# A change to a kernel

A Trainium2 kernel in raw Bass. Each change is traced through the code before it is run; then its result is given, and at the end why.

## The inputs

From the reference program:

~~~python
D_MODEL = 1024
BATCH = 1
SEQ = 512
DEPTH = 2
MIX_WIDTH = D_MODEL
GDN_HEADS = 4
GDN_DK = D_MODEL // 8
GDN_DV = D_MODEL // 8
GDN_CONV = 4
GDN_CHUNK = 64
GDN_QK = GDN_HEADS * GDN_DK
GDN_V = GDN_HEADS * GDN_DV
SC_WIDTH = D_MODEL // 4
SC_CONV = 3
DIFF_HEADS = 4
DIFF_DV = D_MODEL // 16
DIFF_DQK = DIFF_DV // 2
DIFF_QK = DIFF_HEADS * 2 * DIFF_DQK
DIFF_V = DIFF_HEADS * DIFF_DV
ATTN_BLOCK = 128
REL_BUCKETS = 32
REL_MAX_DIST = 128
PEER_HEADS = 8
PEER_KEYS = 128
PEER_EXPERTS = PEER_KEYS * PEER_KEYS
PEER_TOPK = 16
PEER_DKEY = D_MODEL // 4
PEER_BLOCK = 128
EPS = 1e-6
IN_SPLITS = (GDN_QK, GDN_QK, GDN_V, GDN_V, GDN_HEADS, GDN_HEADS,
             SC_WIDTH, SC_WIDTH, SC_WIDTH,
             DIFF_QK, DIFF_QK, DIFF_V)
IN_WIDTH = 2 * GDN_QK + 2 * GDN_V + 2 * GDN_HEADS + 3 * SC_WIDTH + 2 * DIFF_QK + DIFF_V
kernel_name = 'hybrid_gdn_shortconv_diffattn_peer'
_drawn_inputs = setup_inputs
def setup_inputs(seed: int = 0) -> dict:
    key = jax.random.key(seed)
    ks = jax.random.split(key, 20)
    f32 = jnp.float32
    def nrm(k, shape, scale):
        return jax.random.normal(k, shape, f32) * scale
    dt = jnp.exp(jax.random.uniform(ks[6], (DEPTH, GDN_HEADS), f32, math.log(1e-3), math.log(1e-1)))
    return {
        'x': nrm(ks[0], (BATCH, SEQ, D_MODEL), 1.0),
        'rel_bias': nrm(ks[1], (REL_BUCKETS, DIFF_HEADS), 0.5),
        'attn_norm': 1.0 + nrm(ks[2], (DEPTH, D_MODEL), 0.02),
        'w_in': nrm(ks[3], (DEPTH, D_MODEL, IN_WIDTH), D_MODEL ** -0.5),
        'gdn_conv': nrm(ks[4], (DEPTH, GDN_CONV, 2 * GDN_QK + GDN_V), GDN_CONV ** -0.5),
        'gdn_a_log': jnp.log(jax.random.uniform(ks[5], (DEPTH, GDN_HEADS), f32, 1.0, 16.0)),
        'gdn_dt_bias': dt + jnp.log(-jnp.expm1(-dt)),
        'gdn_out_norm': 1.0 + nrm(ks[7], (DEPTH, GDN_DV), 0.02),
        'sc_conv': nrm(ks[8], (DEPTH, SC_CONV, SC_WIDTH), SC_CONV ** -0.5),
        'diff_q_norm': 1.0 + nrm(ks[9], (DEPTH, DIFF_DQK), 0.02),
        'diff_k_norm': 1.0 + nrm(ks[10], (DEPTH, DIFF_DQK), 0.02),
        'diff_lambda': nrm(ks[11], (DEPTH, 4, DIFF_DQK), 0.1),
        'diff_subln': 1.0 + nrm(ks[12], (DEPTH, DIFF_DV), 0.02),
        'w_out': nrm(ks[13], (DEPTH, MIX_WIDTH, D_MODEL), MIX_WIDTH ** -0.5),
        'ffn_norm': 1.0 + nrm(ks[14], (DEPTH, D_MODEL), 0.02),
        'peer_wq': nrm(ks[15], (DEPTH, D_MODEL, PEER_HEADS * PEER_DKEY), D_MODEL ** -0.5),
        'peer_keys': nrm(ks[16], (DEPTH, PEER_HEADS, 2, PEER_KEYS, PEER_DKEY // 2), (PEER_DKEY // 2) ** -0.5),
        'peer_u': nrm(ks[17], (DEPTH, PEER_EXPERTS, D_MODEL), D_MODEL ** -0.5),
        'peer_v': nrm(ks[18], (DEPTH, PEER_EXPERTS, D_MODEL), 0.25),
    }
def setup_inputs(seed=0):
    import zlib
    import numpy as np
    out = dict(_drawn_inputs(seed))
    spreads = {}
    factors = {'gdn_out_norm': 3.085, 'diff_q_norm': 3.234, 'diff_k_norm': 3.213, 'diff_subln': 3.407}
    for name, (base, spread) in spreads.items():
        noise = np.random.default_rng([zlib.crc32(name.encode()), seed]).standard_normal(out[name].shape)
        drawn = base * np.exp(spread * noise) if base else spread * noise
        out[name] = jnp.asarray(drawn.astype(out[name].dtype))
    for name, factor in factors.items():
        out[name] = (out[name] * factor).astype(out[name].dtype)
    return out
~~~

## The kernel

This version passes the check below. Parts that the changes do not touch are left out, as marked.

~~~python
import math
from contextlib import ExitStack
import concourse.bass as bass
import numpy as np
from concourse import mybir
P = 128
D = 1024
SEQ = 512
DEPTH = 2
TILES = SEQ // P
PAIRS = DEPTH * TILES
KC = D // P
EPS = 1e-6
GH = 4
TAPS = 4
SC_TAPS = 3
IN_W = 3592
C_Z, C_B, C_A, C_SC, C_DQ, C_DV = 1536, 2048, 2052, 2056, 2824, 3336
BLK = IN_W // 8
BUCKETS = 32
MASK_ROW = BUCKETS
ROWS_OH = 64
MASKED = -1e30
GW = 1024
STRIP = 512
STRIP_IN = 640
EXPERTS = 16384
TOPK = 16
PH = 8
K = PH * TOPK
UNIT = 4
HALF = K // 2
NV = HALF // UNIT
SLOTS = 18
LEVELS = 7
WSLOTS = 4
PG, PA, P_CW, P_SW, P_ON, P_QG, P_SUB, P_NA, P_DT, P_LAM = 0, 1024, 1032, 1080, 1086, 1214, 1278, 1342, 1346, 1350
P_W = 1351
MODE = ("solo", "follow") + ("lead", "follow") * 3
FRONT = {0: (0,), 2: (2, 3), 4: (4, 5), 6: (6, 7)}
BACK = {0: (1,)}
TAILS = {t: (t,) for t in range(PAIRS)}
def front_of(t):
    return FRONT.get(t, ())
def back_of(t):
    return BACK.get(t, ())
WIDE = 2
PIECES = 4
def blocks_of(g):
    return range(WIDE * g, WIDE * g + WIDE)
def banks_of(kind, g, who):
    return [f"{kind}{b}.{k}" for k in who for b in blocks_of(g)]
# ... lines 53 to 81 left out
BANKS = 4
WEIGHTS = [(t, kind, g, who) for t in range(PAIRS) for kind, g, who in weights_of(t)]
FIRST_ITEM = {(kind, g, k): PIECES * i for i, (t, kind, g, who) in enumerate(WEIGHTS) for k in who}
PRODUCT = {banks_of(kind, g, who)[-1]: PIECES * i + PIECES for i, (t, kind, g, who) in enumerate(WEIGHTS)}
ALL_BANKS = [n for t in range(PAIRS) for n in order_of_banks(t)]
BANK = {n: (i % BANKS, i // BANKS + 1) for i, n in enumerate(ALL_BANKS)}
FULL = {}
# ... lines 89 to 92 left out
TIMES = {"mx_ready": LEVELS, "eg_ready": 3, "gate_arg": 2, "g_ready": 2, "lg_ready": 8, "exp_ready": 8, "attn_ready": 4,
         "gates_arg": 2, "gates_exp": 2, "gelu_ready": 2, "gated": 2, "coef_ready": 2, "idx_ready": 2, "idxR_ready": 2}
def nth(name, k, i=1):
    return TIMES.get(name, 1) * k + i
SELECT = ""
PLAN = {
# ... lines 99 to 122 left out
ORDER = schedule()
ROWS = [(kind, k, n) for t in ORDER for _, kind, k, n, _ in ORDER[t] for _ in range({"U": 1, "V": UNIT}.get(kind, 0))]
QUARTER = P // UNIT
WBUFS = 12
AHEAD = 2
def build(nc, x, rel_bias, attn_norm, w_in, gdn_conv, gdn_a_log, gdn_dt_bias, gdn_out_norm, sc_conv, diff_q_norm,
# ... lines 129 to 131 left out
    ALU = mybir.AluOpType
    ACT = mybir.ActivationFunctionType
    AX = mybir.AxisListType.X
    ctx = ExitStack()
    with ctx:
        def sb(name, cols, dt=f32):
            return ctx.enter_context(nc.sbuf_tensor(name, [P, cols], dt))
        def sem(name):
            return ctx.enter_context(nc.semaphore(name))
        hbuf = sb("hbuf", TILES * D)
        ring = sb("ring", SLOTS * D)
        par1, lam2, taps, sctaps, keys_in = ring[:, 0:P_W], ring[:, 2368:2624], ring[:, 2688:4224], ring[:, 4224:4480], ring[:, 4480:8576]
# ... lines 144 to 148 left out
        par = sb("par", P_W)
        state = sb("state", GH * P)
        strip = sb("strip", 4 * STRIP)
        keyT = sb("keyT", 2 * SEQ)
        vcache = sb("vcache", TILES * 256)
        ident = sb("ident", P)
        triu = sb("triu", P)
# ... lines 156 to 164 left out
        work = [ctx.enter_context(nc.psum_tensor(f"work{b}", [P, 512], f32)) for b in range(BANKS)]
        accs = ctx.enter_context(nc.psum_tensor("accs", [P, D], f32))
        n2U = ctx.enter_context(nc.psum_tensor("n2U", [P, D], f32))
        acc = [accs[:, 512 * c:512 * c + 512] for c in range(2)]
        idle = acc + [n2U[:, 512 * c:512 * c + 512] for c in range(2)]
        S = {n: sem(n) for n in (
# ... lines 171 to 174 left out
            "lg_ready", "exp_ready", "attn_ready", "yd_ready", "acc_read", "gb_sig",
            "dve_chain", "par_loaded", "keys_loaded", "gates_arg", "gates_exp", "gelu_ready", "gated", "coef_ready")}
        full = [sem(f"bank_full{b}") for b in range(BANKS)]
        free = [sem(f"bank_free{b}") for b in range(BANKS)]
# ... lines 179 to 181 left out
        w_used = sem("w_used")
        act_end, pe_end, step_go, dve_drained, drained_tick = sem("act_end"), sem("pe_end"), sem("step_go"), sem("dve_drained"), sem("pool_tick")
        out_done, out_ready = sem("out_done"), sem("out_ready")
        pro_load, pro_bias, pro_misc, pro_pool, pro_dve, pro_pe, pro_scr, pro_done = (sem(n) for n in (
            "pro_load", "pro_bias", "pro_misc", "pro_pool", "pro_dve", "pro_pe", "pro_scr", "pro_done"))
        pro_key, pro_keyT, pro_act, pro_exp, pro_lam = (sem(n) for n in ("pro_key", "pro_keyT", "pro_act", "pro_exp", "pro_lam"))
        pro_strip, pro_gain, pro_taps, pro_rest = sem("pro_strip"), sem("pro_gain"), sem("pro_taps"), sem("pro_rest")
        pro_chain, met, pro_ffn = sem("pro_chain"), sem("steps_met"), sem("pro_ffn")
        def v3(ap, b, c):
            return ap.rearrange("p (b c) -> p b c", b=b, c=c)
        def rep(ap, axis, n):
            s = list(ap.shape)
            return ap.unsqueeze(axis).to_broadcast(s[:axis] + [n] + s[axis:])
        def layer(j):
            return j // TILES
        def cut(ap, size, i):
            return ap[:, i * size:(i + 1) * size]
# ... lines 199 to 208 left out
        def best_of(k):
            return raw(k)[:, 2816:2944]
# ... lines 211 to 223 left out
        def wslot(i, n):
            s = (i % WSLOTS) * 2048
            return wring[:, s:s + KC // PIECES * n].rearrange("p (k n) -> p k n", k=KC // PIECES)
        def steps(step):
            for t in range(PAIRS):
                step(t)
            step(PAIRS)
        def raw(k):
            return (proj, projB)[k % 2]
        def n2(k):
            return n2A
        def mixed(k, kc):
            return nT[:, kc * P:(kc + 1) * P]
        def normed(k, kc):
            return nT[:, kc * P:(kc + 1) * P]
        def par_of(l):
            return (par[:], par1)[l]
        def halves(ap, c):
            return ap[:, HALF * c:HALF * c + HALF].rearrange("p (j q) -> p q j", q=UNIT)
        def quarter(i):
            return slice(QUARTER * i, QUARTER * i + QUARTER)
        def columns(c, o):
            return slice(HALF * c + NV * o, HALF * c + NV * o + NV)
        def row_count(row):
            return 16 * (row // SLOTS + 1)
        def keys_wide(k):
            return P * (k % TILES + 1)
        block = ctx.enter_context(nc.Block())
        @block.sync
        def _(sp):
            h3, x3 = hbuf[:].rearrange("p (t d) -> p t d", t=TILES), x[0].rearrange("(t p) d -> p t d", p=P)
            sp.dma_start(h3[:, 0:1], x3[:, 0:1]).then_inc(pro_load, 16)
            sp.dma_start(par[:, PA:PA + KC], attn_norm[0].rearrange("(k p) -> p k", p=P), allow_slow_non_contiguous=True).then_inc(pro_gain, 16)
            sp.dma_start(bucket_of[0:ROWS_OH], bucket_onehot).then_inc(pro_bias, 16)
            sp.dma_start(bias_of[0:BUCKETS], rel_bias).then_inc(pro_bias, 16)
            def tables():
                sp.wait_ge(pro_act, 8)
                for h in range(4):
                    sp.dma_start(strip_scr[h][:, 0:STRIP_IN], keys_out[:, h * GW:h * GW + STRIP_IN]).then_inc(pro_scr, 16)
                sp.wait_ge(pro_scr, 16 * 4)
                for h in range(4):
                    src = strip_scr[h].rearrange("p n -> (p n)")[127:127 + P * (GW - 1)].rearrange("(p n) -> p n", n=GW - 1)[:, 0:STRIP]
                    sp.dma_start(strip[:, h * STRIP:(h + 1) * STRIP], src).then_inc(pro_strip, 16)
                sp.wait_ge(pro_done, 1)
                sp.wait_ge(pro_ffn, 32)
                sp.dma_start(par_scr[1], par1).then_inc(pro_scr, 16)
                sp.wait_ge(pro_keyT, 8)
                for l in range(DEPTH):
                    sp.dma_start(keys_scr[l], keys_out[:, 2048 * l:2048 * l + 2048]).then_inc(pro_scr, 16)
            for i in range(PIECES * len(WEIGHTS)):
                t, kind, g, who = WEIGHTS[i // PIECES]
                k0 = KC // PIECES * (i % PIECES)
                if i == 16:
                    sp.dma_start(v3(keys_in, 32, P), peer_keys.rearrange("l h p n d -> n (l h p) d")).then_inc(pro_key, 16)
                    sp.dma_start(h3[:, 1:TILES], x3[:, 1:TILES]).then_inc(pro_rest, 16)
                if i == 20:
                    tables()
                if i >= WSLOTS:
                    sp.wait_ge(w_used, i - WSLOTS + 1)
                src, n = {"pj": (w_in_d, WIDE * BLK), "op": (w_out_d, WIDE * 512), "wq": (wq_d, WIDE * 512)}[kind]
                sp.dma_start(wslot(i, n), src[layer(who[0]):layer(who[0]) + 1, :, k0:k0 + KC // PIECES, n * g:n * g + n].rearrange("o p k n -> p (o k) n")
                             ).then_inc(wrow[i % WSLOTS], 16)
            out_d = out[0].rearrange("(t p) d -> p t d", p=P)
            sp.wait_ge(out_ready, 1)
            sp.dma_start(out_d[:, 0:TILES - 1], h3[:, 0:TILES - 1]).then_inc(out_done, 16)
            sp.wait_ge(out_ready, 2)
            sp.dma_start(out_d[:, TILES - 1:TILES], h3[:, TILES - 1:TILES]).then_inc(out_done, 16)
            sp.wait_ge(out_done, 32)
        @block.gpsimd
        def _(pool):
            n = [0]
            def link(ins):
                n[0] += 1
                ins.then_inc(pro_pool, 1)
                pool.wait_ge(pro_pool, n[0])
# ... lines 299 to 335 left out
            def gather(table, idx, row):
                s = row % SLOTS
                nc.gpsimd.indirect_dma_start(ring[:, s * D:(s + 1) * D], None, table, bass.IndirectOffsetOnAxis(ap=idx, axis=0)).then_inc(row_in[s], 16)
            def step(t):
                for _, kind, k, n, row in ORDER[t]:
                    if kind == "U":
                        if n % HALF == 0:
                            pool.wait_ge(idx_ready, nth("idx_ready", k, n // HALF + 1))
                        slot_free(row)
                        gather(uT, idxU[k % 2][:, n:n + 1], row)
                    if kind == "V":
                        if n % NV == 0:
                            pool.wait_ge(idxR_ready, nth("idxR_ready", k, n // NV + 1))
                        for r in range(UNIT):
                            slot_free(row + r)
                            gather(vT, idxR[:, UNIT * n + r:UNIT * n + r + 1], row + r)
            steps(step)
        @block.scalar
        def _(act):
# ... lines 355 to 361 left out
            def empty(name, dst, cols, scale=None, src=None):
                w = filled(name)
                s = w[:, 0:cols] if src is None else src(w)
                kw = {} if scale is None else {"scale": scale}
                nc.scalar.activation(dst, s, ACT.Copy, **kw).then_inc(free[BANK[name][0]], 1)
            def got(name, dst):
                empty(name, dst, 512)
            def got_normed(name, dst, i):
                w = filled(name)
                for k in range(4):
                    ins = nc.scalar.activation(dst[:, P * k:P * k + P], w[:, P * k:P * k + P], ACT.Copy, scale=par[:, PA + 4 * i + k:PA + 4 * i + k + 1])
                ins.then_inc(free[BANK[name][0]], 1)
            roots = [0]
            def root(n):
                roots[0] += 1
                act.wait_ge(S["var_ready"], roots[0])
                nc.scalar.activation(sd[:, 0:n], var[:, 0:n], ACT.Sqrt).then_inc(S["sd_ready"], 1)
            def coef_blocks(k, q):
                if 2 * NV * k + q >= WBUFS:
                    act.wait_ge(usedV, 2 * NV * k + q + 1 - WBUFS)
                if q % NV == 0:
                    act.wait_ge(S["coef_ready"], nth("coef_ready", k, q // NV + 1))
                for r in range(UNIT):
                    d, kk = UNIT * ((2 * NV * k + q) % WBUFS) + r, UNIT * q + r
                    ins = nc.scalar.activation(wv[:, d * QUARTER:(d + 1) * QUARTER], stack[:], ACT.Copy, scale=coefR[:, kk:kk + 1])
                ins.then_inc(blocks_ready, 1)
            def blocks_to(k, q):
                for i in range(q if q % NV == 0 else q + AHEAD, min(q + AHEAD, q // NV * NV + NV - 1) + 1):
                    coef_blocks(k, i)
            def first_norm(k, src, junk_at):
                nc.scalar.activation(junk_at, src, ACT.Square, accum_out=ssq[:, 0:1]).then_inc(S["ssq1_ready"], 1)
                root(1)
            def front(t, mix):
                lead = len(front_of(t)) > 1
                mix("n0")
                for k in front_of(t):
                    if k % 2:
                        mix("n1")
                    act.wait_ge(S["h1_copied"], k + 1 - (k > 1))
                    first_norm(k, n2A[:] if k % 2 else proj[:, 0:1024], proj[:, 2048:3072] if k % 2 else proj[:, 1024:2048])
                if not lead:
                    mix("n1")
                for k in front_of(t):
                    for i in range(2):
                        got_normed(f"nT{i}.{k}", (nTk if k % 2 else nT)[:, 512 * i:512 * i + 512], i)
            def stage_a(t, mix):
                k, X = t, raw(t)
                def proj_out(g):
                    for b in blocks_of(g):
                        mix(f"pj{b}")
                    for f in front_of(t):
                        for b in blocks_of(g):
                            empty(f"pj{b}.{f}", raw(f)[:, b * BLK:(b + 1) * BLK], BLK)
                proj_out(0)
                proj_out(1)
                for i in range(3):
                    empty(f"xT{i}.{k}", v3(conv_x, 12, 131)[:, 4 * i:4 * i + 4, 3:131], 512, src=lambda w: v3(w[:], 4, P))
                mix("xT")
                proj_out(2)
                act.wait_ge(S["gate_arg"], nth("gate_arg", k))
                nc.scalar.activation(beta, X[:, C_B:C_B + 4], ACT.Sigmoid).then_inc(S["gb_sig"], 1)
                nc.scalar.activation(ga1, ga1, ACT.Exp).then_inc(S["gate_exp"], 1)
                act.wait_ge(S["gate_arg"], nth("gate_arg", k, 2))
                nc.scalar.activation(ga2, ga1, ACT.Ln).then_inc(S["gate_ln"], 1)
                act.wait_ge(S["conv_done"], nth("conv_done", k))
                nc.scalar.activation(conv_y, conv_y, ACT.Silu).then_inc(S["silu_done"], 1)
                nc.scalar.activation(X[:, C_Z:C_Z + 512], X[:, C_Z:C_Z + 512], ACT.Silu).then_inc(S["z_silu"], 1)
                proj_out(3)
                got(f"sT0.{k}", sT[:, 0:512])
                empty(f"sT1.{k}", sT[:, 512:768], 256)
                mix("conv")
                empty(f"gcum.{k}", small[:, 84:92], 8)
                act.wait_ge(S["gc_ready"], nth("gc_ready", k))
                nc.scalar.activation(eg, gc, ACT.Exp).then_inc(S["eg_ready"], 1)
                nc.scalar.activation(egl, gl, ACT.Exp).then_inc(S["eg_ready"], 1)
                nc.scalar.activation(ed, gdif, ACT.Exp).then_inc(S["eg_ready"], 1)
                act.wait_ge(S["et_arg"], nth("et_arg", k))
                nc.scalar.activation(et, et, ACT.Exp).then_inc(S["et_ready"], 1)
                for i in range(3):
                    got(f"cN{i}.{k}", proj[:, 512 * i:512 * i + 512])
                mix("cN")
# ... lines 443 to 449 left out
                for m in range(1, LEVELS):
# ... lines 451 to 453 left out
                    if m == LEVELS - 1:
                        w = filled(f"dT.{k}")
                        jj = k % TILES
                        nc.scalar.activation(qTa, w[:, 0:256], ACT.Copy)
                        kdst = v3(keyT[:], 2, SEQ)[:, :, jj * P:(jj + 1) * P]
# ... lines 459 to 487 left out
            def stage_t(t, mix):
                tails = TAILS[t]
                mix("op0")
                mix("op1")
                act.wait_ge(w_used, PRODUCT[f"op1.{tails[-1]}"])
                if t == 0:
                    act.wait_ge(pro_scr, 16 * 7)
                act.dma_start(keysT, keys_scr[layer(t):layer(t) + 1].rearrange("o p n -> p (o n)")).then_inc(S["keys_loaded"], 16)
                mix("nm")
                for k in tails:
                    act.wait_ge(S["h2_copied"], nth("h2_copied", k))
                    nc.scalar.activation(junk, n2(k)[:], ACT.Square, accum_out=ssq[:, 0:1]).then_inc(S["ssq2_ready"], 1)
                    root(1)
                for k in tails:
                    for i in range(2):
                        got(f"mT{i}.{k}", nT[:, 512 * i:512 * i + 512])
                for k in back_of(t):
                    act.wait_ge(pro_rest, 16)
                    first_norm(k, hbuf[:, k * D:(k + 1) * D], projB[:, 0:D])
                    act.wait_ge(S["normed1"], nth("normed1", k))
                for g in range(2):
                    for i in blocks_of(g):
                        mix(f"wq{i}")
                    for k in tails:
                        for i in blocks_of(g):
                            got(f"wq{i}.{k}", raw(k)[:, 512 * i:512 * i + 512])
                for k in tails:
                    for i in range(4):
                        got(f"qT{i}.{k}", qTp[:, 512 * i:512 * i + 512])
                    for i in range(4):
                        got(f"sc{i}.{k}", raw(k)[:, 512 * i:512 * i + 512])
                mix("sc")
                def second_out(g):
                    for f in back_of(t):
                        for b in blocks_of(g):
                            empty(f"pj{b}.{f}", raw(f)[:, b * BLK:(b + 1) * BLK], BLK)
                for f in back_of(t):
                    for i in range(2):
                        got_normed(f"nT{i}.{f}", nT[:, 512 * i:512 * i + 512], i)
                if t == TILES - 1:
                    act.wait_ge(S["normed2"], nth("normed2", t))
                    act.dma_start(par[:], par_scr[1:2].rearrange("o p n -> p (o n)")).then_inc(S["par_loaded"], 16)
                for k in tails:
                    r = "rs"[len(tails) > 1 and k == tails[-1]]
                    for c in range(2):
                        for i in range(8):
                            mix(f"{r}{11 * c + i}")
                        second_out(2 * c)
                        act.wait_ge(S["gates_arg"], nth("gates_arg", k, c + 1))
                        b = best_of(k)[:, HALF * c:HALF * c + HALF]
                        nc.scalar.activation(b, b, ACT.Exp).then_inc(S["gates_exp"], 1)
                        for i in range(8, 11):
                            mix(f"{r}{11 * c + i}")
                        second_out(2 * c + 1)
            def by_quarter(dst, src, c):
                for q in range(UNIT):
                    for o in range(UNIT):
                        ins = nc.scalar.activation(halves(dst, c)[quarter(o), q, :], src[quarter(q), columns(c, o)], ACT.Copy)
                return ins
            def row_numbers(k, c):
                if k:
                    act.wait_ge(usedV, 2 * NV * (k - 1) + NV * (c + 1))
                act.wait_ge(idx_ready, nth("idx_ready", k, c + 1))
                by_quarter(idxR[:], idxU[k % 2], c).then_inc(idxR_ready, 1)
            def coefs(k, c):
                act.wait_ge(S["gated"], nth("gated", k, c + 1))
                by_quarter(coefR[:], hid, c).then_inc(S["coef_ready"], 1)
            def gelu(k, c):
                act.wait_ge(usedU, K * k + HALF * (c + 1))
                h = hid[:, HALF * c:HALF * c + HALF]
                nc.scalar.activation(h, h, ACT.Gelu).then_inc(S["gelu_ready"], 1)
            def finish(t):
                if t == TILES - 1:
                    act.wait_ge(S["par_loaded"], 16)
                act.drain().then_inc(act_end, 1)
                act.wait_ge(step_go, t + 2)
                act.sem_inc(met, 1)
            def exps():
                act.wait_ge(pro_misc, 16 * 17)
                for l in range(DEPTH):
                    na = par_of(l)[:, P_NA:P_NA + 4]
                    nc.scalar.activation(na, na, ACT.Exp).then_inc(pro_exp, 1)
                act.wait_ge(pro_lam, 1)
                nc.scalar.activation(small[:, 0:4], small[:, 0:4], ACT.Exp).then_inc(pro_exp, 1)
            def strips_out():
                for i in range(8):
                    n = (512, STRIP_IN - 512)[i % 2]
                    act.wait_ge(pro_pe, i + 1)
                    nc.scalar.activation(keys_out[:, 512 * i:512 * i + n], idle[i % 4][:, 0:n], ACT.Copy).then_inc(pro_act, 1)
            def keys_back(i0):
                act.wait_ge(pro_strip, 64)
                for i in range(i0, i0 + 4):
                    act.wait_ge(pro_pe, 9 + i)
                    nc.scalar.activation(keys_out[:, 512 * i:512 * i + 512], idle[i % 4], ACT.Copy).then_inc(pro_keyT, 1)
            def prepare(name):
                if name == "pj2":
                    exps()
                if name == "conv":
                    strips_out()
                if name in ("at1", "at2"):
                    keys_back(4 * int(name[2]) - 4)
            act.drain().then_inc(act_end, 1)
            act.wait_ge(step_go, 1)
            act.sem_inc(met, 1)
            def step(t):
                def mix(name):
                    if t == 0:
                        prepare(name)
                    for where, kind, k, n, _ in ORDER[t]:
                        if where != name:
                            continue
                        if kind == "V":
                            blocks_to(k, n)
                        if kind == "G":
                            gelu(k, n)
                        if kind == "R":
                            row_numbers(k, n)
                        if kind == "C":
                            coefs(k, n)
                if t == PAIRS:
                    mix("end")
                    return
                front(t, mix)
                stage_a(t, mix)
                if TAILS[t]:
                    stage_t(t, mix)
                finish(t)
            steps(step)
        @block.tensor
        def _(pe):
            def fill(name):
                b, o = BANK[name]
                if o > 1:
                    pe.wait_ge(free[b], o - 1)
                return work[b]
            def filled(name, ins):
                ins.then_inc(full[BANK[name][0]], 1)
            def out_of(name):
                b, o = BANK[name]
                pe.wait_ge(free[b], o)
            def flip(name, blocks, cols=P):
                w = fill(name)
                for i, s in enumerate(blocks):
                    ins = nc.tensor.transpose(w[:, i * P:(i + 1) * P], s, ident[:])
                filled(name, ins)
            def blocks(ap, n):
                return [ap[:, i * P:(i + 1) * P] for i in range(n)]
            def heads(name, pairs):
                w = fill(name)
                for i, (l, r) in enumerate(pairs):
                    ins = nc.tensor.matmul(w[:, i * P:(i + 1) * P], l, r, start=True, stop=True)
                filled(name, ins)
            def rows_v(k, q, row):
                if q == 0 and k:
                    pe.wait_ge(S["acc_read"], nth("acc_read", k - 1))
                pe.wait_ge(blocks_ready, 2 * NV * k + q + 1)
                for r in range(UNIT):
                    pe.wait_ge(row_in[(row + r) % SLOTS], row_count(row + r))
                for c in range(2):
                    for r in range(UNIT):
                        d, s = UNIT * ((2 * NV * k + q) % WBUFS) + r, (row + r) % SLOTS
                        ins = nc.tensor.matmul(acc[c][quarter(r), :], wv[:, d * QUARTER:(d + 1) * QUARTER], ring[:, s * D + 512 * c:s * D + 512 * c + 512],
                                               start=(q == 0), stop=(q == 2 * NV - 1))
                ins.then_inc(usedV, 1)
            def product(kind, g, who, left, n):
# ... lines 653 to 667 left out
            def first_left(k, kc):
                return (nTk if k % 2 else nT[:])[:, kc * P:(kc + 1) * P]
# ... lines 670 to 771 left out
                def turned(h):
                    pe.wait_ge(S["attn_ready"], nth("attn_ready", k, h + 1))
                    o = (h % 2) * 1024
                    flip(f"aT{h}.{k}", blocks(lgs[:, o:o + wide], wide // P))
# ... lines 776 to 797 left out
            def stage_t(t, mix):
                tails = TAILS[t]
                for k in tails:
                    out_of(f"yT.{k}")
                    out_of(f"zT.{k}")
                    pe.wait_ge(S["ysc_ready"], nth("ysc_ready", k))
                product("op", 0, tails, mixed, 512)
                for i in range(2):
                    mix(f"op{i}")
                mix("nm")
                for k in tails:
                    pe.wait_ge(S["normed2"], nth("normed2", k))
                    for i in range(2):
                        flip(f"mT{i}.{k}", blocks(n2(k)[:, 512 * i:512 * i + 512], 4))
                for k in tails:
                    for i in range(2):
                        out_of(f"mT{i}.{k}")
                for i in range(4):
                    if i % WIDE == 0:
                        product("wq", i // WIDE, tails, normed, 512)
                    mix(f"wq{i}")
                for k in tails:
                    for i in range(4):
                        out_of(f"wq{i}.{k}")
                        flip(f"qT{i}.{k}", blocks(raw(k)[:, 512 * i:512 * i + 512], 4))
                    pe.wait_ge(S["keys_loaded"], 16 * (1 + sum(bool(TAILS[s]) for s in range(t))))
                    for i in range(4):
                        out_of(f"qT{i}.{k}")
                        heads(f"sc{i}.{k}", [(qTp[:, 512 * i + a * P:512 * i + (a + 1) * P], keysT[:, 512 * i + a * P:512 * i + (a + 1) * P]) for a in range(4)])
                mix("sc")
                for f in back_of(t):
                    pe.wait_ge(S["normed1"], nth("normed1", f))
                    for i in range(2):
                        flip(f"nT{i}.{f}", blocks(second[:, 512 * i:512 * i + 512], 4))
                    for i in range(2):
                        out_of(f"nT{i}.{f}")
                    for g in range(4):
                        product("pj", g, (f,), lambda k, kc: nT[:, kc * P:(kc + 1) * P], BLK)
                for r in "rs"[:len(tails)]:
                    for i in range(22):
                        mix(f"{r}{i}")
# ... lines 839 to 852 left out
                            pe.wait_ge(pro_act, i - 3)
                        n = (512, STRIP_IN - 512)[q]
                        nc.tensor.matmul(idle[i % 4][:, 0:n], bias_wide[0:ROWS_OH, h * P:(h + 1) * P], bucket_of[0:ROWS_OH, 512 * q:512 * q + n],
                                         start=True, stop=True).then_inc(pro_pe, 1)
            def key_columns(i0):
                pe.wait_ge(pro_key, 16)
                for i in range(i0, i0 + 4):
                    pe.wait_ge(pro_act, min(8, i + 5))
                    if i >= 4:
                        pe.wait_ge(pro_keyT, i - 3)
                    for a in range(4):
                        b = 4 * i + a
                        ins = nc.tensor.transpose(idle[i % 4][:, a * P:(a + 1) * P], keys_in[:, b * P:(b + 1) * P], ident[:])
                    ins.then_inc(pro_pe, 1)
            def prepare(name):
                if name == "pj2":
                    tap_columns()
                if name == "conv":
                    bias_strips()
                if name in ("at1", "at2"):
                    key_columns(4 * int(name[2]) - 4)
            pe.wait_ge(pro_pool, 2)
            pe.drain().then_inc(pe_end, 1)
            pe.wait_ge(step_go, 1)
            pe.sem_inc(met, 1)
            def step(t):
                def mix(name):
                    if t == 0:
                        prepare(name)
                    for where, kind, k, n, row in ORDER[t]:
                        if where == name and kind == "V":
                            rows_v(k, n, row)
                if t == PAIRS:
                    mix("end")
                    return
                stage_a(t, mix)
                if TAILS[t]:
                    stage_t(t, mix)
                pe.drain().then_inc(pe_end, 1)
                pe.wait_ge(step_go, t + 2)
                pe.sem_inc(met, 1)
            steps(step)
        @block.vector
        def _(dve):
            count = {}
            V = nc.vector
            def link(ins, signal="dve_chain"):
                if isinstance(signal, str):
                    count[signal] = count.get(signal, 0) + 1
                    signal = (S[signal], count[signal])
                ins.then_inc(signal[0], 1)
                dve.wait_ge(*signal)
            def filled(name):
                b, o = BANK[name]
                if name in PRODUCT:
                    dve.wait_ge(w_used, PRODUCT[name])
                else:
                    dve.wait_ge(full[b], FULL[name])
                return work[b], (free[b], o)
            def emptied(name):
                b, o = BANK[name]
                dve.wait_ge(free[b], o)
            roots = [0]
            def root(n, width):
                V.tensor_scalar(var[:, 0:n], ssq[:, 0:n], 1.0 / width, EPS, ALU.mult, ALU.add).then_inc(S["var_ready"], 1)
                roots[0] += 1
                dve.wait_ge(S["sd_ready"], roots[0])
                link(V.reciprocal(rstd[:, 0:n], sd[:, 0:n]))
            def squares(tmp, ap, n, w):
                link(V.tensor_tensor(tmp, ap, ap, ALU.mult))
                link(V.tensor_reduce(ssq[:, 0:n], v3(tmp, n, w), AX, ALU.add))
            def dot(k, kk, row):
                if k and kk % HALF == 0:
                    dve.wait_ge(S["coef_ready"], nth("coef_ready", k - 1, kk // HALF + 1))
                s = row % SLOTS
                dve.wait_ge(row_in[s], row_count(row))
                rw = ring[:, s * D:(s + 1) * D]
                V.tensor_tensor_reduce(out=rw, in0=rw, in1=n2U[:], scale=1.0, scalar=0.0, op0=ALU.mult, op1=ALU.add,
                                       accum_out=hid[:, kk:kk + 1]).then_inc(usedU, 1)
# ... lines 932 to 934 left out
                    for i in range(n):
                        ins = V.max(out=vals[:, 16 * i + o:16 * i + o + 8], in_=src[:, w * i:w * i + w])
                    link(ins)
                    mix(f"{r}{o0 + 3 * part}")
                    for i in range(n):
                        ins = V.max_index(out=inds[:, 16 * i + o:16 * i + o + 8], in_max=vals[:, 16 * i + o:16 * i + o + 8], in_values=src[:, w * i:w * i + w])
                    link(ins)
                    if part == 0:
                        mix(f"{r}{o0 + 1}")
                    if part == 0:
                        for i in range(n):
                            ins = V.match_replace(out=src[:, w * i:w * i + w], in_to_replace=vals[:, 16 * i:16 * i + 8],
                                                  in_values=src[:, w * i:w * i + w], imm_value=-3e38)
                        link(ins)
                        mix(f"{r}{o0 + 2}")
            def first_norm(k, at, dst):
                dve.wait_ge(S["ssq1_ready"], nth("ssq1_ready", k))
                root(1, D)
                V.tensor_scalar(dst, at, rstd[:, 0:1], None, ALU.mult).then_inc(S["normed1"], 1)
            def stage_a(t, mix):
                k, X = t, raw(t)
                jj, front = k % TILES, front_of(t)
                last = jj == TILES - 1
                if front:
                    link(V.tensor_copy(proj[:, 0:1024], cut(hbuf, D, jj)), "h1_copied")
                mix("n0")
                x3, y3, t3 = v3(conv_x, 12, 131), v3(conv_y, 12, P), v3(X[:, 0:1536], 12, P)
                link(V.tensor_copy(x3[:, :, 0:3], v3(hist, 12, 3)))
                for f in front:
                    if f % 2:
                        link(V.tensor_copy(n2A[:], cut(hbuf, D, f % TILES)), "h1_copied")
                    at = n2A[:] if f % 2 else proj[:, 0:1024]
                    first_norm(f, at, at)
                mix("n1")
                for b in range(4):
                    mix(f"pj{b}")
                for i in range(3):
                    emptied(f"xT{i}.{k}")
                cw = v3(par[:, P_CW:P_CW + 48], 12, TAPS)
                def tap(t):
                    link(V.tensor_tensor(t3, x3[:, :, t:t + P], rep(cw[:, :, t], 2, P), ALU.mult))
                    link(V.tensor_tensor(y3, y3, t3, ALU.add), "conv_done" if t == TAPS - 1 else "dve_chain")
                link(V.tensor_tensor(y3, x3[:, :, 0:P], rep(cw[:, :, 0], 2, P), ALU.mult))
                tap(1)
                mix("xT")
                mix("pj4")
                if front:
                    emptied(f"pj4.{k}")
                link(V.tensor_tensor(xa, X[:, C_A:C_A + 4], par[:, P_DT:P_DT + 4], ALU.add))
                link(V.tensor_scalar(ga1, xa, -1.0, None, ALU.mult))
                link(V.tensor_tensor(ga1, ga1, xa, ALU.min), "gate_arg")
                tap(2)
                mix("pj5")
                dve.wait_ge(S["gate_exp"], nth("gate_exp", k))
                link(V.tensor_scalar(ga1, ga1, 1.0, None, ALU.add), "gate_arg")
                tap(3)
                mix("pj6")
                dve.wait_ge(S["gate_ln"], nth("gate_ln", k))
                link(V.scalar_tensor_tensor(out=g, in0=xa, scalar=0.0, in1=ga2, op0=ALU.max, op1=ALU.add))
                link(V.tensor_tensor(g, g, par[:, P_NA:P_NA + 4], ALU.mult), "g_ready")
                link(V.tensor_copy(v3(gbc, 4, P), rep(g, 2, P)), "g_ready")
                link(V.memset(hist, 0.0) if last else V.tensor_copy(v3(hist, 12, 3), x3[:, :, P:P + 3]))
                mix("pj7")
                emptied(f"sT0.{k}")
                emptied(f"sT1.{k}")
                s3, sw = v3(xs, 2, P + 2), v3(par[:, P_SW:P_SW + 6], 2, SC_TAPS)
                ya_at = X[:, 512:768]
                ya, yb = v3(ya_at, 2, P), v3(X[:, 768:1024], 2, P)
                link(V.tensor_copy(s3[:, :, 0:2], v3(shist, 2, 2)))
                link(V.tensor_tensor(s3[:, :, 2:P + 2], v3(sT[:, 256:512], 2, P), v3(sT[:, 512:768], 2, P), ALU.mult))
                link(V.tensor_tensor(ya, s3[:, :, 0:P], rep(sw[:, :, 0], 2, P), ALU.mult))
                for i in range(1, SC_TAPS):
                    link(V.tensor_tensor(yb, s3[:, :, i:i + P], rep(sw[:, :, i], 2, P), ALU.mult))
                    link(V.tensor_tensor(ya, ya, yb, ALU.add))
                link(V.tensor_tensor(nT[:, 512:768], ya_at, sT[:, 0:256], ALU.mult), "ysc_ready")
                link(V.memset(shist, 0.0) if last else V.tensor_copy(v3(shist, 2, 2), s3[:, :, P:P + 2]))
                mix("conv")
# ... lines 1012 to 1041 left out
                def level(m):
                    link(V.scalar_tensor_tensor(out=v3((mxa, mxb)[m % 2], 4, P), in0=rep(depth[:], 1, 4), scalar=m + 1.0, in1=v3(lt, 4, P),
                                                op0=ALU.is_equal, op1=ALU.mult), "mx_ready")
# ... lines 1045 to 1118 left out
            def stage_t(t, mix):
                tails = TAILS[t]
                for i in range(2):
                    mix(f"op{i}")
                for k in tails:
                    for i in range(2):
                        w, fr = filled(f"op{i}.{k}")
                        hh = hbuf[:, k % TILES * D + 512 * i:k % TILES * D + 512 * i + 512]
                        link(V.tensor_tensor(hh, hh, w[:], ALU.add), fr)
                for k in tails:
                    link(V.tensor_copy(n2(k)[:], cut(hbuf, D, k % TILES)), "h2_copied")
                mix("nm")
                if t == 0:
                    dve.wait_ge(pro_ffn, 32)
                    dve.wait_ge(pro_rest, 16)
                for k in tails:
                    dve.wait_ge(S["ssq2_ready"], nth("ssq2_ready", k))
                    root(1, D)
                    link(V.scalar_tensor_tensor(out=n2(k)[:], in0=n2(k)[:], scalar=rstd[:, 0:1], in1=par[:, PG:PG + D],
                                                op0=ALU.mult, op1=ALU.mult), "normed2")
                for f in back_of(t):
                    first_norm(f, hbuf[:, f * D:(f + 1) * D], second)
                for i in range(4):
                    mix(f"wq{i}")
                mix("sc")
                for k in tails:
                    for c in range(2):
                        select(t, k, c, mix)
# ... lines 1147 to 1151 left out
                def part(ap, n):
                    return ap[:, n * c:n * c + n]
# ... lines 1154 to 1161 left out
                i4 = topf.rearrange("p (h a k) -> p h a k", h=PH, a=2)[:, hc]
                if c == 0:
                    for i in range(4):
                        emptied(f"sc{i}.{TAILS[t][-1]}")
                link(V.tensor_tensor(cd.rearrange("p (h a b) -> p h a b", h=PH // 2, a=TOPK), rep(t4[:, :, 0, :], 3, TOPK), rep(t4[:, :, 1, :], 2, TOPK), ALU.add))
                top16(PH // 2, 256, cd, bs, ps, mix, r, o + 4)
                b3 = v3(bs, PH // 2, TOPK)
                gs, gr = part(gsum, PH // 2), part(grec, PH // 2)
                link(V.tensor_copy(gs, b3[:, :, 0]))
                link(V.tensor_tensor(b3, b3, rep(gs, 2, TOPK), ALU.subtract), "gates_arg")
                o4 = oh.rearrange("p (h k a) -> p h k a", h=PH // 2, k=TOPK)
                for half, e in ((0, ea), (1, eb)):
                    if half == 0:
                        link(V.tensor_scalar(px, ps, 4, None, ALU.logical_shift_right))
                    else:
                        link(V.tensor_scalar(px, ps, 15, None, ALU.bitwise_and))
                    link(V.tensor_copy(pf, px))
                    link(V.tensor_tensor(v3(oh, HALF, TOPK), rep(pf, 2, TOPK), rep(iota16, 1, HALF), ALU.is_equal))
                    link(V.tensor_tensor(o4, o4, rep(i4[:, :, half, :], 2, TOPK), ALU.mult))
                    link(V.tensor_reduce(e, v3(oh, HALF, TOPK), AX, ALU.add))
                    mix(f"{r}{o + 8 + half}")
                link(V.scalar_tensor_tensor(out=ea, in0=ea, scalar=float(P), in1=eb, op0=ALU.mult, op1=ALU.add))
                if k >= 2:
                    dve.wait_ge(idxR_ready, nth("idxR_ready", k - 2, c + 1))
                V.tensor_scalar(part(idxU[k % 2][:], HALF), ea, float(EXPERTS * layer(k)), None, ALU.add).then_inc(idx_ready, 1)
                dve.wait_ge(S["gates_exp"], nth("gates_exp", k, c + 1))
                link(V.tensor_reduce(gs, b3, AX, ALU.add))
                link(V.reciprocal(gr, gs))
                link(V.tensor_tensor(v3(part(gateU[k % 2][:], HALF), PH // 2, TOPK), b3, rep(gr, 2, TOPK), ALU.mult))
                mix(f"{r}{o + 10}")
            def sums_in(k):
                dve.wait_ge(usedV, 2 * NV * (k + 1))
                hh = cut(hbuf, D, k % TILES)
                link(V.tensor_tensor(hh, hh, accs[:], ALU.add), "acc_read")
            def gated_by(k, c):
                dve.wait_ge(S["gelu_ready"], nth("gelu_ready", k, c + 1))
                h = slice(HALF * c, HALF * c + HALF)
                link(V.tensor_tensor(hid[:, h], hid[:, h], gateU[k % 2][:, h], ALU.mult), "gated")
            def meet(t):
                dve.drain().then_inc(dve_drained, 1)
                dve.wait_ge(dve_drained, t + 2)
                dve.wait_ge(act_end, t + 2)
                dve.wait_ge(pe_end, t + 2)
                dve.sem_inc(met, 1)
                dve.sem_inc(step_go, 1)
            def step(t):
                def mix(name):
                    if t == 0 and name == "n1":
                        prepare()
                    for where, kind, k, n, row in ORDER[t]:
                        if where != name:
                            continue
                        if kind == "U":
                            dot(k, n, row)
                        if kind == "S":
                            sums_in(k)
                        if kind == "C":
                            gated_by(k, n)
                        if kind == "N":
                            if k:
                                dve.wait_ge(usedU, K * k)
                            link(V.tensor_copy(n2U[:], n2(k)[:]))
                        if kind == "S" and t == PAIRS:
                            dve.sem_inc(out_ready, 1)
                if t == PAIRS:
                    mix("end")
                    return
                stage_a(t, mix)
                if TAILS[t]:
                    stage_t(t, mix)
                mix("turn")
                meet(t)
            n = [0]
            def plink(ins):
                n[0] += 1
                ins.then_inc(pro_chain, 1)
                dve.wait_ge(pro_chain, n[0])
            def prepare():
                plink(V.memset(bias_wide[0:ROWS_OH], 0.0))
                plink(V.memset(bias_wide[MASK_ROW:MASK_ROW + 1], MASKED))
                strict, col, row, xr, sh = sketch[:, 0:128], sketch[:, 128:256].bitcast(i32), sketch[:, 256:384].bitcast(i32), sketch[:, 384:512].bitcast(i32), sketch[:, 512:640]
                for i in range(UNIT):
                    V.tensor_copy(stack[quarter(i), :], ident[quarter(i), quarter(i)])
                plink(V.tensor_copy(iota16, sketch[:, 640:656].bitcast(i32)))
                plink(V.tensor_tensor(xr, col, row, ALU.bitwise_xor))
                plink(V.tensor_copy(sh, xr))
                plink(V.tensor_scalar(depth[:], sh, 1.0, None, ALU.is_ge))
                for m in range(1, LEVELS):
                    plink(V.scalar_tensor_tensor(out=depth[:], in0=sh, scalar=float(2 ** m), in1=depth[:], op0=ALU.is_ge, op1=ALU.add))
                plink(V.tensor_tensor(depth[:], depth[:], strict, ALU.mult))
                dve.wait_ge(pro_misc, 16 * 17)
                for l in range(DEPTH):
                    dl = lam2[:, l * P:(l + 1) * P]
                    for i in range(2):
                        plink(V.tensor_tensor(dl[:, 64 * i:64 * i + 32], dl[:, 64 * i:64 * i + 32], dl[:, 64 * i + 32:64 * i + 64], ALU.mult))
                        plink(V.tensor_reduce(small[:, 2 * l + i:2 * l + i + 1], dl[:, 64 * i:64 * i + 32], AX, ALU.add))
                V.memset(small[:, 4:5], 0.0).then_inc(pro_lam, 1)
                dve.wait_ge(pro_taps, 1)
                for l in range(DEPTH):
                    pl = par_of(l)
                    plink(V.tensor_copy(v3(pl[:, P_CW:P_CW + 48], 12, TAPS), v3(accs[:, 0:96], 12, 8)[:, :, TAPS * l:TAPS * l + TAPS]))
                    plink(V.tensor_copy(v3(pl[:, P_SW:P_SW + 6], 2, SC_TAPS), v3(accs[:, 128:144], 2, 8)[:, :, SC_TAPS * l:SC_TAPS * l + SC_TAPS]))
                    plink(V.tensor_scalar(pl[:, P_QG:P_QG + 32], pl[:, P_QG:P_QG + 32], 32 ** -0.5, None, ALU.mult))
                    init = 0.8 - 0.6 * math.exp(-0.3 * l)
                    plink(V.tensor_scalar(pl[:, P_SUB:P_SUB + 64], pl[:, P_SUB:P_SUB + 64], 1.0 - init, None, ALU.mult))
                dve.wait_ge(pro_bias, 32)
                V.tensor_copy(v3(bias_wide[0:BUCKETS], 4, P), rep(bias_of[0:BUCKETS], 2, P)).then_inc(pro_dve, 1)
                dve.wait_ge(pro_exp, 3)
                for l in range(DEPTH):
                    pl = par_of(l)
                    init = 0.8 - 0.6 * math.exp(-0.3 * l)
                    lam = pl[:, P_LAM:P_LAM + 1]
                    plink(V.tensor_scalar(pl[:, P_NA:P_NA + 4], pl[:, P_NA:P_NA + 4], -1.0, None, ALU.mult))
                    plink(V.tensor_tensor(lam, small[:, 2 * l + 1:2 * l + 2], small[:, 2 * l:2 * l + 1], ALU.subtract))
                    plink(V.tensor_scalar(lam, lam, -init, None, ALU.add))
                V.memset(small[:, 5:6], 0.0).then_inc(pro_done, 1)
            dve.wait_ge(pro_pool, 13)
            dve.wait_ge(pro_load, 16)
            dve.wait_ge(pro_gain, 16)
            meet(-1)
            steps(step)
_INS = ["x", "rel_bias", "attn_norm", "w_in", "gdn_conv", "gdn_a_log", "gdn_dt_bias", "gdn_out_norm", "sc_conv", "diff_q_norm",
        "diff_k_norm", "diff_lambda", "diff_subln", "w_out", "ffn_norm", "peer_wq", "peer_keys", "peer_u", "peer_v"]
def _bucket_onehot():
    half = BUCKETS // 2
    d = SEQ - 1 - np.arange(GW)
    n = np.maximum(d, 0)
    large = half + (np.log(np.maximum(n, half).astype(np.float32) / np.float32(half)) / np.float32(math.log(128 / half))
                    * np.float32(BUCKETS - half)).astype(np.int32)
    bucket = np.where(n < half, n, np.minimum(large, BUCKETS - 1))
    bucket = np.where(d >= 0, bucket, MASK_ROW)
    oh = np.zeros((ROWS_OH, GW), np.float32)
    oh[bucket, np.arange(GW)] = 1.0
    return oh
def kernel(**inputs):
    import numpy as _np
    import concourse.bacc as _bacc
    from concourse import mybir as _mybir
    from concourse.bass_utils import run_bass_kernel_spmd as _run
    nc = _bacc.Bacc("TRN2", target_bir_lowering=False, num_devices=1)
    arrays, args = {}, []
    for name in _INS + ["bucket_onehot"]:
        a = _np.ascontiguousarray(inputs[name] if name in inputs else _bucket_onehot())
        arrays[f"in_{name}"] = a
        args.append(nc.dram_tensor(f"in_{name}", a.shape, _mybir.dt.from_np(a.dtype), kind="ExternalInput").ap())
    args.append(nc.dram_tensor("out_0", (1, SEQ, D), _mybir.dt.float32, kind="ExternalOutput").ap())
    args.append(nc.dram_tensor("strip_scr", (4, P, GW), _mybir.dt.float32).ap())
    args.append(nc.dram_tensor("keys_scr", (DEPTH, P, 2048), _mybir.dt.float32).ap())
    args.append(nc.dram_tensor("par_scr", (DEPTH, P, P_W), _mybir.dt.float32).ap())
    args.append(nc.dram_tensor("proj_scr", (P, IN_W), _mybir.dt.float32).ap())
    build(nc, *args)
    r = _run(nc, [arrays], core_ids=[0])
    return r.results[0]["out_0"]
~~~

## The check

Each version is built for the chip and then run in the instruction-level simulator with its race detector on. The run must end, and the outputs must be finite and agree with the reference within bounds. A version can fail by a data race, a semaphore race, a deadlock, NaN or inf, wrong values, a read of memory that it has not written, or a refusal by the build. The simulator fills memory that was never written with NaN and refuses most reads of bytes that still belong to an earlier tile.

## Change 1, to the kernel above

~~~diff
--- before.py
+++ after.py
@@ -556,12 +556,6 @@
                 act.wait_ge(usedU, K * k + HALF * (c + 1))
                 h = hid[:, HALF * c:HALF * c + HALF]
                 nc.scalar.activation(h, h, ACT.Gelu).then_inc(S["gelu_ready"], 1)
-            def finish(t):
-                if t == TILES - 1:
-                    act.wait_ge(S["par_loaded"], 16)
-                act.drain().then_inc(act_end, 1)
-                act.wait_ge(step_go, t + 2)
-                act.sem_inc(met, 1)
             def exps():
                 act.wait_ge(pro_misc, 16 * 17)
                 for l in range(DEPTH):
@@ -611,7 +605,6 @@
                 stage_a(t, mix)
                 if TAILS[t]:
                     stage_t(t, mix)
-                finish(t)
             steps(step)
         @block.tensor
         def _(pe):
@@ -888,9 +881,6 @@
                 stage_a(t, mix)
                 if TAILS[t]:
                     stage_t(t, mix)
-                pe.drain().then_inc(pe_end, 1)
-                pe.wait_ge(step_go, t + 2)
-                pe.sem_inc(met, 1)
             steps(step)
         @block.vector
         def _(dve):
@@ -1197,11 +1187,11 @@
                 dve.wait_ge(S["gelu_ready"], nth("gelu_ready", k, c + 1))
                 h = slice(HALF * c, HALF * c + HALF)
                 link(V.tensor_tensor(hid[:, h], hid[:, h], gateU[k % 2][:, h], ALU.mult), "gated")
-            def meet(t):
+            def meet():
                 dve.drain().then_inc(dve_drained, 1)
-                dve.wait_ge(dve_drained, t + 2)
-                dve.wait_ge(act_end, t + 2)
-                dve.wait_ge(pe_end, t + 2)
+                dve.wait_ge(dve_drained, 1)
+                dve.wait_ge(act_end, 1)
+                dve.wait_ge(pe_end, 1)
                 dve.sem_inc(met, 1)
                 dve.sem_inc(step_go, 1)
             def step(t):
@@ -1230,7 +1220,6 @@
                 if TAILS[t]:
                     stage_t(t, mix)
                 mix("turn")
-                meet(t)
             n = [0]
             def plink(ins):
                 n[0] += 1
@@ -1278,7 +1267,7 @@
             dve.wait_ge(pro_pool, 13)
             dve.wait_ge(pro_load, 16)
             dve.wait_ge(pro_gain, 16)
-            meet(-1)
+            meet()
             steps(step)
 _INS = ["x", "rel_bias", "attn_norm", "w_in", "gdn_conv", "gdn_a_log", "gdn_dt_bias", "gdn_out_norm", "sc_conv", "diff_q_norm",
         "diff_k_norm", "diff_lambda", "diff_subln", "w_out", "ffn_norm", "peer_wq", "peer_keys", "peer_u", "peer_v"]
~~~

### Trace

1. The hunks, in order.
 - Scalar: `finish(t)` is deleted. It held the `par_loaded` wait at t = 3, the drain with `act_end`, the `step_go` wait at t + 2 and the `met` increment.
 - Scalar `step`: the call `finish(t)` is deleted.
 - Tensor `step`: the drain with `pe_end`, the `step_go` wait and the `met` increment are deleted.
 - Vector `meet`: it loses its argument, and its three waits now take the constant 1.
 - Vector `step`: `meet(t)` is deleted.
 - Vector start: `meet(-1)` becomes `meet()`.
 No buffer, shape or bank is changed.

2. The barrier that remains. Before the change, `meet(-1)` waited for t + 2 = 1 on `dve_drained`, `act_end` and `pe_end`. The new form waits for 1 on each. Scalar still runs `act.drain().then_inc(act_end, 1)` and `act.wait_ge(step_go, 1)`. Tensor does the same with `pe_end`. Each of the three semaphores gets one increment, and `step_go` gets one. The start barrier has matching counts and cannot hang on these lines.

3. Who else waits on the removed increments? The printed waits on `step_go`, `act_end`, `pe_end` and `dve_drained` are only those in the barrier. `met` has no printed waiter: sync waits on `w_used`, `pro_*` and `out_*`, and pool's `step` waits on `idx_ready` and `idxR_ready`. `slot_free` and pool's lines 299 to 335 are left out. `met` now ends at 3 instead of 27, so whether an unseen wait needs more cannot be decided here. The printed lines give no hang.

4. PSUM banks across a step boundary. Can PE fill a bank for step t + 1 while step t still reads it? `fill` does `pe.wait_ge(free[b], o - 1)` with o counted over `ALL_BANKS`, which spans all steps. Each reader increments `free[b]` on its last read of the bank. The counts are global, so the bank handoff never needed the barrier. That suspicion closes on `if o > 1: pe.wait_ge(free[b], o - 1)`.

5. Accumulators across a boundary. `rows_v(k, 0, row)` starts writing `acc` after `pe.wait_ge(S["acc_read"], nth("acc_read", k - 1))`, and `sums_in` waits for `usedV` at 16(k + 1)·NV/8, with NV = 16, so 32(k + 1). For k = 1 the wait is 64. Both are cumulative and independent of steps.

6. `proj` and `n2A` at the start of step 2. DVE runs `V.tensor_copy(proj[:, 0:1024], cut(hbuf, D, jj))` with `h1_copied`. Step 1 works in `raw(1) = projB`, but ACT also writes `proj[:, 0:1536]` in `cN`, which belongs to the delta part. By DVE's end of step 1, `select` has run `emptied(f"sc{i}.1")`. ACT emptied `sc` after PE computed it, and PE's earlier products precede that. PE matmuls finish in program order by the Trainium skill's TensorE page, so the `cN` readers on PE are behind. ACT's squares into `proj[:, 1024:2048]` wait for `h1_copied`: `k + 1 - (k > 1)` gives 2 for k = 2 and 3 for k = 3, after copies at k = 0, 2 and 3 with k = 1 making none. This place is ordered by the data chain.
 The same chain covers `n2A` for k = 3: PE's `mT` transposes of step 1 precede the `sc` matmuls that DVE awaited.

7. `keysT` across steps. ACT reissues `act.dma_start(keysT, ...)` at step t after `w_used` reaches `PRODUCT[f"op1.{tails[-1]}"]`. That PE product is later in PE order than the previous step's `sc` matmuls. PE then waits for `16 * (1 + ...)`: 16 at t = 0, 64 at t = 3, 128 at t = 7. Each load is awaited before its reader, and the count survives the removal.

8. `par` is also loaded by DMA. At t = TILES - 1 = 3, `stage_t` on ACT runs `act.wait_ge(S["normed2"], nth("normed2", t))`, which is 4, and then `act.dma_start(par[:], par_scr[1:2]...).then_inc(S["par_loaded"], 16)`. The write covers all 1351 columns of 128 partitions, replacing layer 0's parameters with layer 1's. Is the source ready? Sync stores `par_scr[1]` before the keys stores, and ACT's `pro_scr` wait of 16 * 7 at t = 0 covers it. Are the old readers finished? The last printed layer-0 read on DVE is `par[:, PG:PG + D]`, covered by `normed2` = 4. The write side is ordered against the past.

9. Who waits for it to land? The only printed wait on `par_loaded` was `act.wait_ge(S["par_loaded"], 16)` in `finish(3)`, and that line is deleted. Previously ACT could not raise `act_end` to 5 until it passed, so DVE and PE were held as well.

10. The next reader of `par`, traced on ACT. After the DMA issue, `stage_t(3)` runs only `mix` calls, `gates_arg` waits and `ACT.Exp`, since `back_of(3)` is empty. Then comes `front(4)`: `front_of(4)` is (4, 5). ACT waits for `h1_copied` at 4 and 5 and for `var_ready`, then runs `got_normed("nT0.4", ...)`. That reads `scale=par[:, PA + 4 * i + k:PA + 4 * i + k + 1]`, columns 1024 to 1031, inside the DMA destination. The ACT helpers in `mix` (`blocks_to`, `gelu`, `row_numbers`, `coefs`) are printed and none waits on `par_loaded`. `filled` is left out, but its use is a bank wait of the PE handoff.

11. Could another event order the DMA before that read? The same engine's issue order does not. The Trainium skill's DMA page says the ordering available is the completion semaphore at its full count, and placing work on the same queue is no substitute. The `keysT` load of step 4 is issued later than `front(4)` and has its own semaphore. `h1_copied` and `nT0.4` come from DVE and PE, neither of which waits for the DMA. Nothing printed orders them.

12. DVE has the same exposure in step 4: `cw = v3(par[:, P_CW:P_CW + 48], 12, TAPS)` feeds `rep(cw[:, :, 0], 2, P)`, and `par[:, P_DT:P_DT + 4]` and `par[:, P_NA:P_NA + 4]` follow. The preceding waits are `emptied(f"xT{i}.4")`, which again descend from ACT without the `par_loaded` wait. In time the load of about 692 KB probably lands during the long selection of step 3, so values may come out right, yet no semaphore expresses that.

13. Weighing. Banks, accumulators, `keysT`, `proj` and `n2A` stay ordered by their own counts. The load of `par` in step 3 against ACT's scale reads in `front(4)` is unordered on every schedule, and a race detector that follows semaphores should report it. A hang through an unseen wait on `met` is possible but unsupported by any printed line. The forecast is a data race on `par`.

Verdict before the run: it fails with a data race (chance of passing: 4 in 100).

### Result

The version failed with a data race.

~~~text
RaceCondition: Single-core race (core 0)
READ(par) without proper synchronization with prior op WRITE(par) that updates par_loaded to 16, but this READ only waited on par_loaded >= 0. The prior op is SDMA packets on HWDGE queue of Activation (qActDynamicHW) engines 0,1,2,3,4,5,6,7,8,9,10,11,12,13,14,15 (#4 on engine 0).
Prior Instruction I-9222 : ACT DMACopy wait:S[normed2]>=4 out=[dt.float32@par_set:[[1351, 128], [1, 1351]]] in=[dt.float32@par_scr_set+172928:[[1351, 128], [1, 1351]]] queue=qActDynamicHW mode=Copy oob_is_err=True cce_op=AluOpType.bypass single_packet=False ant_dge_precooked=True  update:S[par_loaded]+=16
Current Instruction I-9326 : ACT Activation wait:S[bank_full0]>=75 out=[dt.float32@nT_set:[[1024, 128], [1, 128]]] in=[dt.float32@work0_set:[[512, 128], [1, 128]], 0, dt.float32@par_set+1024:[[1351, 128], [1, 1]], 0] func=ActivationFunctionType.Copy 
~~~

## Trying a fix

Steps 9 to 11 found it. I-9222 is the load of `par` issued after `normed2` reached 4; I-9326, the cut message's reader, takes `par_set+1024` as `got_normed`'s scale with `par_loaded` waited to 0. ACT needs the wait for 16 before that read; DVE inherits it through `emptied`.

~~~diff
--- before.py
+++ after.py
@@ -402,4 +402,6 @@
                 if not lead:
                     mix("n1")
+                if t == TILES:
+                    act.wait_ge(S["par_loaded"], 16)
                 for k in front_of(t):
                     for i in range(2):
~~~

ACT now waits for 16 on `par_loaded` in `front(4)`, ahead of `got_normed`. DVE's first printed layer-1 reads follow `emptied("xT0.4")` to `emptied("xT2.4")`, whose increments ACT posts after that wait. The load needs only `normed2` at 4, already awaited at issue, so no cycle arises. The remaining risk is another race across the boundaries from step 4 on; the boundaries 1 to 3 have the same pattern and drew no report before this one. Chance of passing: 87 in 100.

The patched version passed the check.

The run confirms that one ACT wait suffices for `par` in the simulator; the patched version was not run on a chip. It cures the fault and keeps every step barrier removed. ACT gives up running those scale copies while the load is unfinished. No other printed place needs mending.

## Why change 1 failed

The rule comes from the Trainium skill's DMA page: a DMA's bytes are ordered for a reader only once its completion semaphore reaches the full count, and issue on the same engine does not order them. Before the change, the wait in `finish(3)` stood in ACT's own stream ahead of `front(4)`.

A chip is exposed too: an unlanded load would give layer 0's parameters to layer 1. The long selection of step 3 likely hides this in time, but nothing guarantees it (not run).

The trace in hindsight. The forecast was right, and by the real cause: steps 9 to 11 decided it. Step 10 is false in one number: `got_normed("nT0.4", ...)` "reads ... columns 1024 to 1031". With i = 0 it reads 1024 to 1027; `nT1.4` reads 1028 to 1031. Step 6 gives `proj[:, 1024:2048]` as the target of both squares; for k = 3 the code writes `proj[:, 2048:3072]`. Step 12's DVE exposure existed in the failing version; in the patched version DVE's printed reads are ordered through ACT's wait and `emptied(f"xT{i}.4")`. Step 3's doubt about an unseen waiter on `met` is settled for the simulator, since the patched version also lacks those increments and ends. Step 6 rested partly on left-out `cN` readers; the passing run reported no race there. Step 10 rested on the left-out `filled`; the message's `par_loaded >= 0` shows that nothing before the read, `filled` included, had waited for the load.

To carry over. When a per-step barrier is removed, list every semaphore wait inside the removed block. For a DMA completion wait, find the first later access on each engine that depends on the transfer, a read of its destination or a write to its source or destination, and the wait that orders it.
